# A change to a kernel

A Trainium2 kernel in Tile. Each change is traced through the code before it is run; then its result is given, and at the end why.

## The inputs

From the reference program:

~~~python
D_MODEL = 1024
BATCH = 1
SEQ = 256
DEPTH = 1
GMLP_WIDTH = D_MODEL
GMLP_GROUPS = 4
GMLP_CHUNK = 128
N_HEADS = 8
HEAD_DIM = D_MODEL // N_HEADS
ATTN_WIDTH = N_HEADS * HEAD_DIM
MOBA_BLOCK = 256
MOBA_TOPK = 3
MOBA_QCHUNK = 16
N_EXPERTS = 32
TOP_K = 4
D_EXPERT = D_MODEL
SWIGLU_LIMIT = 7.0
SWIGLU_ALPHA = 1.702
MOE_BLOCK = 256
LN_EPS = 1e-5
DEEPNORM_ALPHA = (2 * DEPTH) ** 0.25
DEEPNORM_BETA = (8 * DEPTH) ** -0.25
IN_SPLITS = (GMLP_WIDTH, GMLP_WIDTH, ATTN_WIDTH, ATTN_WIDTH, ATTN_WIDTH, D_MODEL, D_MODEL)
IN_COLS = sum(IN_SPLITS)
kernel_name = "hybrid_gmlp_moba_moe_deepnorm"
_drawn_inputs = setup_inputs
def setup_inputs(seed: int = 0) -> dict:
    key = jax.random.key(seed)
    ks = jax.random.split(key, 24)
    f32 = jnp.float32
    def nrm(k, shape, scale):
        return jax.random.normal(k, shape, f32) * scale
    D, L, E, F = D_MODEL, DEPTH, N_EXPERTS, D_EXPERT
    C, G = GMLP_CHUNK, GMLP_GROUPS
    return {
        "x": nrm(ks[0], (BATCH, SEQ, D), 1.0),
        "ln_in_g": 1.0 + nrm(ks[1], (D,), 0.02),
        "ln_in_b": nrm(ks[2], (D,), 0.02),
        "w_in": nrm(ks[3], (L, D, IN_COLS), D ** -0.5),
        "gmlp_ln_g": 1.0 + nrm(ks[4], (L, GMLP_WIDTH), 0.02),
        "gmlp_ln_b": nrm(ks[5], (L, GMLP_WIDTH), 0.02),
        "w_spatial": nrm(ks[6], (L, G, C, C), C ** -0.5),
        "b_spatial": 1.0 + nrm(ks[7], (L, G, C), 0.02),
        "w_branch_a": nrm(ks[8], (L, GMLP_WIDTH, D), GMLP_WIDTH ** -0.5),
        "w_branch_b": nrm(ks[9], (L, ATTN_WIDTH, D), ATTN_WIDTH ** -0.5),
        "w_out": nrm(ks[10], (L, D, D), DEEPNORM_BETA * D ** -0.5),
        "ln_mix_g": 1.0 + nrm(ks[11], (L, D), 0.02),
        "ln_mix_b": nrm(ks[12], (L, D), 0.02),
        "w_router": nrm(ks[13], (L, D, E), D ** -0.5),
        "b_router": nrm(ks[14], (L, E), 0.01),
        "w_up": nrm(ks[15], (L, E, D, 2 * F), D ** -0.5),
        "b_up": nrm(ks[16], (L, E, 2 * F), 0.01),
        "w_down": nrm(ks[17], (L, E, F, D), DEEPNORM_BETA * F ** -0.5),
        "b_down": nrm(ks[18], (L, E, D), 0.01),
        "ln_ffn_g": 1.0 + nrm(ks[19], (L, D), 0.02),
        "ln_ffn_b": nrm(ks[20], (L, D), 0.02),
    }
def setup_inputs(seed=0):
    import zlib
    import numpy as np
    out = dict(_drawn_inputs(seed))
    spreads = {}
    factors = {'gmlp_ln_g': 74.075,
     'gmlp_ln_b': 79.767,
     'b_spatial': 58.538,
     'b_router': 3.477,
     'b_up': 8.0,
     'b_down': 8.0,
     'ln_ffn_g': 23.04,
     'ln_ffn_b': 23.807}
    for name, (base, spread) in spreads.items():
        noise = np.random.default_rng([zlib.crc32(name.encode()), seed]).standard_normal(out[name].shape)
        drawn = base * np.exp(spread * noise) if base else spread * noise
        out[name] = __import__('jax').numpy.asarray(drawn.astype(out[name].dtype))
    for name, factor in factors.items():
        out[name] = (out[name] * factor).astype(out[name].dtype)
    return out
~~~

## The kernel

This version passes the check below. Parts that the changes do not touch are left out, as marked.

~~~python
from contextlib import ExitStack
import concourse.bass as bass
import concourse.tile as tile
from concourse import mybir
from concourse._compat import with_exitstack
FT = mybir.dt.float32
FR = mybir.dt.float32r
BF = mybir.dt.bfloat16
I32 = mybir.dt.int32
U32 = mybir.dt.uint32
AF = mybir.ActivationFunctionType
OP = mybir.AluOpType
AX = mybir.AxisListType
PSUM = bass.MemoryType.PSUM
P = 128
D = 1024
T = 2
NC = 8
H = 8
HD = 128
G = 4
NE = 32
TOPK = 4
CAP = 64
POOL_U = (0, 1, 3)
MS = {mybir.EngineType.PE}
STARTS = {mybir.EngineType.PE, mybir.EngineType.DVE, mybir.EngineType.Activation}
GRP = 4
NOV = 16
WIDE = (8, 20)
NV = NE + len(WIDE)
NB = NV + NOV
EPS = 1e-5
LIMIT = 7.0
SW_ALPHA = 1.702
ALPHA = 2.0 ** 0.25
@with_exitstack
def tile_kernel(ctx: ExitStack, tc: tile.TileContext, x, ln_in_g, ln_in_b, w_in, gmlp_ln_g, gmlp_ln_b,
# ... lines 39 to 41 left out
    keep = ctx.enter_context(tc.tile_pool(name="keep", bufs=1))
    ringp = ctx.enter_context(tc.tile_pool(name="ring", bufs=1))
    small = ctx.enter_context(tc.tile_pool(name="small", bufs=2))
    s1 = ExitStack()
    bank = {"pool": s1.enter_context(tc.tile_pool(name="psum1", bufs=1, space=PSUM)), "mm": 4, "tp": 2, "at": 2}
    def ps_mm():
        return bank["pool"].tile([P, 512], FT, name="mm", bufs=bank["mm"])
    def ps_tp():
        return bank["pool"].tile([P, 512], FT, name="tp", bufs=bank["tp"])
    def ps_at():
        return bank["pool"].tile([P, 512], FT, name="at", bufs=bank["at"])
    def bcast(src, n):
        return bass.AP(tensor=src.tensor, offset=src.offset, ap=[[0, P], [1, n]])
    x_t = x[0].rearrange("(t p) d -> p t d", p=P)
    out_t = out[0].rearrange("(t p) d -> p t d", p=P)
    R = [ringp.tile([P, 8192], FT, name=f"R{i}") for i in range(4)]
    xn = keep.tile([P, T, D], FT, name="xn")
    acc = keep.tile([P, T, D], FT, name="acc")
    for t in range(T):
        nc.sync.dma_start(xn[:, t], x_t[:, t])
    ident = keep.tile([P, P], FT, name="ident")
    nc.vector.memset(ident, 1.0)
    nc.gpsimd.affine_select(ident, ident, pattern=[[-1, P]], compare_op=OP.is_equal, fill=0.0, base=0,
                            channel_multiplier=1)
    mhalf = keep.tile([P, 1], FT, name="mhalf")
    nc.vector.memset(mhalf, -0.5)
    lnrow = keep.tile([2 * NC, P], FT, name="lnrow")
    nc.scalar.dma_start(lnrow[:NC], ln_in_g.rearrange("(c p) -> c p", p=P))
    nc.scalar.dma_start(lnrow[NC:], ln_in_b.rearrange("(c p) -> c p", p=P))
    lm = keep.tile([P, 2, NC], FT, name="lm")
    wr = keep.tile([P, NC, NE], FT, name="wr")
    rb = keep.tile([P, NE], FT, name="rb")
    bup = keep.tile([P, 512], FT, name="bup")
    def sub(r, lo, shape):
        n = shape[0] * shape[1] if len(shape) == 2 else shape[0]
        v = R[r][:, lo:lo + n]
        if len(shape) == 2:
            v = v.rearrange("p (a b) -> p a b", a=shape[0])
        return v
# ... lines 81 to 104 left out
    n_pieces = 2 * len(mats)
    def load_piece(i):
        src = mats[i // 2][:, (i % 2) * 512:(i % 2) * 512 + 512].rearrange("(c p) n -> p c n", p=P)
        dst = piece_v[i % 3]
        if i == 0:
            for j in range(4):
                nc.sync.dma_start(dst[:, 2 * j:2 * j + 2], src[:, 2 * j:2 * j + 2])
        else:
            nc.sync.dma_start(dst, src)
    wu = w_up[0].rearrange("e (p c) n -> e p (c n)", c=NC)
    wd = w_down[0].rearrange("e (p c) n -> e p (c n)", c=NC)
    block_pos = [p for p in range(NE) for _ in range(2 if p in WIDE else 1)]
    blocks = [[v for v in range(NV) if block_pos[v] == p] for p in range(NE)]
# ... lines 118 to 127 left out
    frees = {i: u for i, u in enumerate(uses) if u not in uses[i + 1:]}
    ring = {}
    expert_at = {0: 0, 1: 1}
    dyn = {}
    def load_next(slot):
        if len(ring) == len(order):
            return
        p, k = order[len(ring)]
        ring[p, k] = slot
        dst = R[slot]
        if p not in expert_at:
            expert_at[p] = nc.values_load(dyn["ids"][0:1, block_pos.index(p):block_pos.index(p) + 1],
                                          engines=[mybir.EngineType.SP], min_val=0, max_val=NE - 1)
        e = expert_at[p]
        row = (wd if k == "d" else wu)
        row = row[e] if isinstance(e, int) else row[bass.ds(e, 1)].rearrange("o p n -> (o p) n")
        src = row if k == "d" else row[:, 0:8192] if k == "a" else row[:, 8192:16384]
        if len(ring) == len(order):
            for j in range(4):
                nc.sync.dma_start(dst[:, j * 2048:(j + 1) * 2048], src[:, j * 2048:(j + 1) * 2048])
        else:
            nc.sync.dma_start(dst, src)
    for i in range(3):
        load_piece(i)
    sp1 = s1.enter_context(tc.tile_pool(name="s1", bufs=1))
# ... lines 153 to 163 left out
    mask1 = sp1.tile([P, 256], FT, name="mask1")
    nc.gpsimd.memset(mask1, 0.0)
    nc.gpsimd.affine_select(mask1, mask1, pattern=[[-1, 256]], compare_op=OP.is_ge, fill=-3.0e38, base=128,
                            channel_multiplier=1)
    hTh = sp1.tile([P, NC, 256], FR, name="hTh")
    hTl = sp1.tile([P, NC, 256], FR, name="hTl")
    yTh = sp1.tile([P, NC, 256], FR, name="yTh")
    yTl = sp1.tile([P, NC, 256], FR, name="yTl")
    def ln_stats(src):
        st = small.tile([P, 2, 6], FT, name="st")
        for j in range(2):
            nc.vector.bn_stats(st[:, j], src[:, j * 512:(j + 1) * 512])
        mv = small.tile([P, 4], FT, name="mv")
        nc.vector.bn_aggr(mv[:, 0:2], st)
        nc.vector.tensor_scalar(mv[:, 2:3], mv[:, 1:2], EPS, None, op0=OP.add)
        nc.gpsimd.tensor_tensor(mv[:, 3:4], mv[:, 2:3], mhalf, op=OP.pow)
        def finish(dst):
            nc.vector.tensor_scalar(dst, src, mv[:, 0:1], mv[:, 3:4], op0=OP.subtract, op1=OP.mult)
        return finish
    def ln_norm(src, dst):
        ln_stats(src)(dst)
    def split_psum(ps, hi, lo):
        nc.scalar.activation(hi, ps, AF.Copy)
        nc.vector.tensor_tensor(lo, ps, hi.bitcast(FT), op=OP.subtract)
    lnc = sp1.tile([P, 2, NC], FT, name="lnc")
    def first_T(j):
        ps = ps_tp() if j < 2 else ps_at()
# ... lines 191 to 201 left out
        nc.vector.tensor_tensor(hTl[:, 2 * j:2 * j + 2], tmp[:, o:o + 2], hTh[:, 2 * j:2 * j + 2].bitcast(FT),
                                op=OP.subtract)
    nc.gpsimd.affine_select(ws_raw, ws_raw, pattern=[[0, G], [-1, P]], compare_op=OP.is_ge, fill=0.0, base=0,
                            channel_multiplier=1)
    bsT = sp1.tile([P, G], FT, name="bsT")
    def spatial_prep():
        ps = ps_tp()
        for g in range(G):
            nc.tensor.transpose(ps[:, g * P:(g + 1) * P], ws_raw[:, g], ident)
        nc.scalar.activation(wsT, ps.rearrange("p (g s) -> p g s", g=G), AF.Copy)
        ps = ps_tp()
        nc.tensor.transpose(ps[:, :G], bs_raw, ident[:G, :G])
        nc.vector.tensor_copy(bsT, ps[:, :G])
    def to_T(src, dh, dl, halves=(0, 1)):
        for hf in halves:
            for t in range(T):
                ps = ps_tp()
                for i in range(4):
                    c = 4 * hf + i
                    nc.tensor.transpose(ps[:, i * P:(i + 1) * P], src[:, t, c * P:(c + 1) * P], ident)
                v = ps.rearrange("p (c q) -> p c q", c=4)
                split_psum(v, dh[:, 4 * hf:4 * hf + 4, t * P:(t + 1) * P], dl[:, 4 * hf:4 * hf + 4, t * P:(t + 1) * P])
    def gmlp_norm():
        for t in range(T):
            ln_norm(va[:, t], va[:, t])
            nc.gpsimd.tensor_tensor(va[:, t], va[:, t], gmlp_gb[:, 0], op=OP.mult)
            nc.gpsimd.tensor_tensor(va[:, t], va[:, t], gmlp_gb[:, 1], op=OP.add)
    def spatial():
# ... lines 230 to 241 left out
        to_T(ua, yTh, yTl)
    def qk_T(src, dst, hf):
        for j in range(2):
            ps = ps_tp()
            for i in range(2):
                hd = 4 * hf + 2 * j + i
                for t in range(T):
                    o = i * 256 + t * P
                    nc.tensor.transpose(ps[:, o:o + P], src[:, t, hd * HD:(hd + 1) * HD], ident)
            hd = 4 * hf + 2 * j
            nc.scalar.activation(dst[:, hd:hd + 2], ps.rearrange("p (h q) -> p h q", h=2), AF.Copy)
    nmax = sp1.tile([P, 2, H], FT, name="nmax")
    ssum = sp1.tile([P, 2, H], FT, name="ssum")
    srec = sp1.tile([P, 2, H], FT, name="srec")
    SCALE = HD ** -0.5
# ... lines 257 to 305 left out
    def split(u):
        if u >= len(units):
            return
        i, j = units[u]
        w = piece_v[i % 3][:, 2 * j:2 * j + 2]
        hi = sp1.tile([P, 2, 512], FR, name="whi", bufs=3)
        lo = sp1.tile([P, 2, 512], FR, name="wlo", bufs=3)
        nc.scalar.activation(hi, w, AF.Copy)
        eng = nc.gpsimd if u in POOL_U else nc.vector
        eng.tensor_tensor(lo, w, hi.bitcast(FT), op=OP.subtract)
        wsplit[u] = (hi, lo)
    def evac(i, ps):
        nm, hf = names[i // 2], i % 2
        s = slice(hf * 512, hf * 512 + 512)
        for t in range(T):
            p = ps[t]
            if nm == "va":
                nc.scalar.activation(va[:, t, s], p, AF.Gelu)
            elif nm == "ua":
                nc.scalar.activation(ua[:, t, s], p, AF.Gelu)
            elif nm == "q":
                nc.scalar.activation(q_s[:, t, s], p, AF.Copy)
            elif nm == "k":
                nc.scalar.activation(k_s[:, t, s], p, AF.Copy)
            elif nm == "v":
                nc.scalar.activation(v_s[:, t, s], p, AF.Copy)
            elif nm == "ga":
                nc.scalar.activation(G1[:, t, s], p, AF.Sigmoid)
            elif nm == "gb":
                nc.scalar.activation(G2[:, t, s], p, AF.Sigmoid)
            elif nm == "A":
                nc.vector.tensor_tensor(G1[:, t, s], p, G1[:, t, s], op=OP.mult)
            elif nm == "B":
                nc.vector.tensor_tensor(G2[:, t, s], p, G2[:, t, s], op=OP.mult)
                nc.vector.tensor_tensor(G1[:, t, s], G1[:, t, s], G2[:, t, s], op=OP.add)
            else:
                nc.vector.scalar_tensor_tensor(acc[:, t, s], acc[:, t, s], ALPHA, p, op0=OP.mult, op1=OP.add)
    LOOK = 2
    def product(i, first=None):
        a_h, a_l = {"A": (yTh, yTl), "B": (yTh, yTl)}.get(names[i // 2], (hTh, hTl))
        ps = [ps_mm(), ps_mm()]
        for j in range(4):
            u = 4 * i + j
            split(u + LOOK)
            if first and 0 < j < 3:
                first(j + 1)
            hi, lo = wsplit.pop(u)
            todo = [(k, cc, t) for cc in range(2) for t in range(T) for k in range(3)]
            for k, cc, t in sorted(todo, key=lambda q: q[0]) if first else todo:
                c = 2 * j + cc
                nc.tensor.matmul(ps[t], (a_l if k == 1 else a_h)[:, c, t * P:(t + 1) * P], (lo if k == 2 else hi)[:, cc],
                                 start=c == 0 and k == 0, stop=c == NC - 1 and k == 2)
        return ps
    with tc.manual_schedule(engines=STARTS):
        ps = ps_at()
# ... lines 361 to 371 left out
    for i in range(n_pieces):
        nm, hf = names[i // 2], i % 2
        ps = product(i) if i else ps0
        if i:
            evac(i, ps)
        else:
            for t in range(T):
                nc.gpsimd.tensor_tensor(acc[:, t], xn[:, t], lnin_gb[:, 0], op=OP.mult)
                nc.gpsimd.tensor_tensor(acc[:, t], acc[:, t], lnin_gb[:, 1], op=OP.add)
            spatial_prep()
        if i + 3 < n_pieces:
            load_piece(i + 3)
        if nm == "va" and hf == 1:
            gmlp_norm()
        if nm == "q":
# ... lines 387 to 393 left out
        if nm == "A" and hf == 1:
            attend()
            load_next(2)
            load_next(3)
        if nm == "B":
            to_T(G1, hTh, hTl, (hf,))
    load_next(0)
    s1.close()
    bank.update(pool=ctx.enter_context(tc.tile_pool(name="psum2", bufs=1, space=PSUM, reuse_waits="tile")), mm=5, tp=1)
    sp2 = ctx.enter_context(tc.tile_pool(name="s2", bufs=1, reuse_waits="tile"))
    xT = [sp2.tile([P, NC, GRP * CAP], FT, name=f"xT{i}") for i in range(2)]
    AA = sp2.tile([P, 2048], FT, name="AA")
    hT2 = AA.rearrange("p (c q) -> p c q", c=NC)
    g_bc = xT[1][:, 0:4].rearrange("p c q -> p (c q)")
    bd = xT[1][:NE + 1, 4:8].rearrange("p c q -> p (c q)")
    nc.gpsimd.dma_start(g_bc, bcast(ln_mix_g[0], D))
    nc.gpsimd.dma_start(bd[:NE], b_down[0])
    nc.gpsimd.dma_start(bd[NE:NE + 1], ln_mix_b)
    iota_e = sp2.tile([P, NE], FT, name="iota_e")
    nc.gpsimd.iota(iota_e, pattern=[[1, NE]], base=0, channel_multiplier=0, allow_small_or_imprecise_dtypes=True)
    iota_s = sp2.tile([P, P], FT, name="iota_s")
    nc.gpsimd.iota(iota_s.rearrange("p (a s) -> p a s", a=2), pattern=[[0, 2], [1, CAP]], base=1, channel_multiplier=0, allow_small_or_imprecise_dtypes=True)
    ones = sp2.tile([P, P], BF, name="ones")
    nc.vector.memset(ones, 1.0)
    before = sp2.tile([P, P], BF, name="before")
    nc.gpsimd.affine_select(before, ones, pattern=[[1, P]], compare_op=OP.is_gt, fill=0.0, base=0,
                            channel_multiplier=-1)
    iota_p = sp2.tile([P, 1], FT, name="iota_p")
    nc.gpsimd.iota(iota_p, pattern=[[0, 1]], base=0, channel_multiplier=1, allow_small_or_imprecise_dtypes=True)
    iota_pn = sp2.tile([P, 4], FT, name="iota_pn")
    nc.gpsimd.iota(iota_pn, pattern=[[-1, 4]], base=0, channel_multiplier=1, allow_small_or_imprecise_dtypes=True)
    onesf = sp2.tile([NE, P], FT, name="onesf")
    nc.vector.memset(onesf, 1.0)
    pos_of = sp2.tile([NE, NB], FT, name="pos_of")
    off = sp2.tile([NE, NB], FT, name="off")
    nc.vector.memset(off[:, :NV], 0.0)
    seconds = [block_pos.index(w) + 1 for w in WIDE]
    for i, (lo, hi) in enumerate(zip([0] + seconds, seconds + [NV])):
        nc.gpsimd.iota(pos_of[:, lo:hi], pattern=[[1, hi - lo]], base=lo - i, channel_multiplier=0,
                       allow_small_or_imprecise_dtypes=True)
    for v in seconds:
        nc.vector.memset(off[:, v:v + 1], float(CAP))
    nc.gpsimd.iota(pos_of[:, NV:], pattern=[[1, NOV]], base=0, channel_multiplier=0, allow_small_or_imprecise_dtypes=True)
    ps = ps_at()
    for c in range(NC):
        nc.tensor.matmul(ps[:, :NE], lm[:, 1, c:c + 1].to_broadcast([P, P]), wr[:, c], start=c == 0, stop=c == NC - 1)
    nc.vector.tensor_tensor(rb, ps[:, :NE], rb, op=OP.add)
    wrg = wr
    nc.vector.tensor_tensor(wrg, wr, lm[:, 0, :, None].to_broadcast([P, NC, NE]), op=OP.mult)
    gates = sp2.tile([P, T, NE + 1], FT, name="gates")
    nc.vector.memset(gates[:, :, NE], ALPHA)
    maskb = sp2.tile([P, T, NE], BF, name="maskb")
    rk = sp2.tile([P, T, NE], FT, name="rk")
    zn = xn
    for t in range(T):
        zp = zn[:, t].rearrange("p (c q) -> p q c", c=NC)
        st = small.tile([P, 2, 6], FT, name="st")
        for j in range(2):
            nc.vector.bn_stats(st[:, j], acc[:, t, j * 512:(j + 1) * 512])
        mv = small.tile([P, 4], FT, name="mv")
        nc.vector.bn_aggr(mv[:, 0:2], st)
        nc.vector.tensor_scalar(mv[:, 2:3], mv[:, 1:2], EPS, None, op0=OP.add)
        nc.gpsimd.tensor_tensor(mv[:, 3:4], mv[:, 2:3], mhalf, op=OP.pow)
        nc.vector.tensor_scalar(zp, acc[:, t].rearrange("p (q c) -> p q c", c=NC), mv[:, 0:1], mv[:, 3:4],
                                op0=OP.subtract, op1=OP.mult)
        for j in range(2):
            ps = ps_tp()
            for i in range(4):
                c = 4 * j + i
                nc.tensor.transpose(ps[:, i * P:(i + 1) * P], zn[:, t, c * P:(c + 1) * P], ident)
            nc.scalar.activation(hT2[:, 4 * j:4 * j + 4, t * P:(t + 1) * P], ps.rearrange("p (c q) -> p c q", c=4),
                                 AF.Copy)
        ps = ps_at()
        for c in range(NC):
            nc.tensor.matmul(ps[:, :NE], hT2[:, c, t * P:(t + 1) * P], wrg[:, c], start=c == 0, stop=c == NC - 1)
        lg = sp2.tile([P, NE], FT, name="lg", bufs=2)
        nc.vector.tensor_tensor(lg, ps[:, :NE], rb, op=OP.add)
        v8 = sp2.tile([P, 8], FT, name="v8", bufs=2)
        nc.vector.max(v8, lg)
        i8 = sp2.tile([P, 8], U32, name="i8", bufs=2)
        nc.vector.max_index(i8, v8, lg)
        i4 = sp2.tile([P, TOPK], FT, name="i4", bufs=2)
        nc.vector.tensor_copy(i4, i8[:, :TOPK])
        eq = sp2.tile([P, NE, TOPK], FT, name="eq", bufs=1)
        nc.vector.tensor_tensor(eq, iota_e[:, :, None].to_broadcast([P, NE, TOPK]),
                                i4[:, None, :].to_broadcast([P, NE, TOPK]), op=OP.is_equal)
        mk = sp2.tile([P, NE], FT, name="mk", bufs=2)
        nc.vector.tensor_reduce(mk, eq, axis=AX.X, op=OP.add)
        nc.vector.tensor_copy(maskb[:, t], mk)
        ps = ps_at()
        nc.tensor.matmul(ps[:, :NE], before, maskb[:, t], start=True, stop=t == 0)
        if t:
            nc.tensor.matmul(ps[:, :NE], ones, maskb[:, 0], start=False, stop=True)
        nc.vector.scalar_tensor_tensor(rk[:, t], ps[:, :NE], 1.0, mk, op0=OP.add, op1=OP.mult)
        nv = sp2.tile([P, 4], FT, name="nv", bufs=2)
        nc.vector.tensor_scalar(nv[:, 0:1], v8[:, 0:1], -1.0, None, op0=OP.mult)
        ex = sp2.tile([P, NE], FT, name="ex", bufs=1)
        nc.scalar.activation(ex, lg, AF.Exp, bias=nv[:, 0:1])
        nc.vector.scalar_tensor_tensor(ex, ex, 1.0, mk, op0=OP.mult, op1=OP.mult, accum_out=nv[:, 1:2])
        nc.vector.reciprocal(nv[:, 2:3], nv[:, 1:2])
        nc.vector.tensor_scalar(gates[:, t, :NE], ex, nv[:, 2:3], None, op0=OP.mult)
    def one_hot(rank_cols, n):
        pt = sp2.tile([P, T, GRP, P], FT, name="pt", bufs=2)
        for t in range(T):
            nc.vector.tensor_tensor(pt[:, t, :n], iota_s[:, None, :].to_broadcast([P, n, P]),
                                    rank_cols(t)[:, :, None].to_broadcast([P, n, P]), op=OP.is_equal)
        return pt
    def gather(pt, dst, n):
        w = n * CAP
        for j in range(4):
            ps = ps_at()
            for i in range(2):
                c = 2 * j + i
                for t in range(T):
                    nc.tensor.matmul(ps[:, i * w:(i + 1) * w], zn[:, t, c * P:(c + 1) * P], pt[:, t, :n, :CAP],
                                     start=t == 0, stop=t == T - 1)
            for i in range(2):
                c = 2 * j + i
                if i:
                    nc.vector.tensor_scalar(dst[:, c, :w], ps[:, i * w:(i + 1) * w], lm[:, 0, c:c + 1],
                                            lm[:, 1, c:c + 1], op0=OP.mult, op1=OP.add)
                else:
                    nc.scalar.activation(dst[:, c, :w], ps[:, i * w:(i + 1) * w], AF.Identity,
                                         scale=lm[:, 0, c:c + 1], bias=lm[:, 1, c:c + 1])
    def scatter_T(pt, i):
        ps = ps_at()
        for t in range(T):
            nc.tensor.transpose(ps[:, t * P:(t + 1) * P], pt[:, t, i], ident)
        qt = sp2.tile([P, T, P], FR, name="qt", bufs=2)
        nc.vector.tensor_copy(qt, ps[:, :T * P].rearrange("p (t q) -> p t q", t=T))
        return qt
    def up_bias(ps, sel):
        for h in range(2):
            for j in range(2):
                nc.tensor.matmul(ps[h][j * CAP:(j + 1) * CAP], sel(2 * j + h), bup, start=True, stop=False)
    def up_mm(ps, w, xs, c0, last, hooks=None):
        v = w.rearrange("p (c n) -> p c n", c=4)
        order = [(h, c) for h in range(2) for c in range(4)] if last else [(h, c) for c in range(4) for h in range(2)]
        for n, (h, c) in enumerate(order):
            for j in range(2):
                nc.tensor.matmul(ps[h][j * CAP:(j + 1) * CAP], xs[:, c0 + c],
                                 v[:, c, j * D + h * 512:j * D + h * 512 + 512], start=False,
                                 stop=last and c == 3)
            for f in (hooks or {}).get(n, []):
                f()
    def swiglu(ps, act):
        av = act.rearrange("p (c q) -> p q c", c=NC)
        for h in range(2):
            gg = sp2.tile([CAP, 512], FT, name="gg", bufs=2)
            sg = sp2.tile([CAP, 512], FT, name="sg", bufs=2)
            uu = av[:, h * 64:(h + 1) * 64]
            nc.vector.tensor_scalar(gg, ps[h][:CAP], LIMIT, None, op0=OP.min)
            nc.scalar.activation(sg, gg, AF.Sigmoid, scale=SW_ALPHA)
            nc.vector.tensor_scalar(uu, ps[h][CAP:].rearrange("p (q c) -> p q c", c=NC), LIMIT, -LIMIT, op0=OP.min,
                                    op1=OP.max)
            nc.gpsimd.tensor_tensor(gg, gg, sg, op=OP.mult)
            nc.vector.scalar_tensor_tensor(uu, uu, 1.0, gg.rearrange("p (q c) -> p q c", c=NC), op0=OP.add, op1=OP.mult)
    def act_T(act):
        ps = ps_tp()
        for c in range(NC):
            nc.tensor.transpose(ps[:, c * CAP:(c + 1) * CAP], act[:, c * P:(c + 1) * P], ident[:CAP, :CAP])
        at = sp2.tile([P, NC, CAP], FT, name="actT", bufs=2)
        nc.vector.tensor_copy(at, ps.rearrange("p (c q) -> p c q", c=NC))
        return at
    def down(at, w):
        py = ps_mm()
        v = w.rearrange("p (c n) -> p c n", c=NC)
        for c in range(NC):
            for j in range(2):
                nc.tensor.matmul(py[j * CAP:(j + 1) * CAP], at[:, c], v[:, c, j * 512:(j + 1) * 512], start=c == 0,
                                 stop=c == NC - 1)
        y = sp2.tile([P, 2, 512], FR, name="y", bufs=1)
        for j in range(2):
            a, b = (slice(0, CAP), slice(CAP, P)) if j == 0 else (slice(CAP, P), slice(0, CAP))
            nc.scalar.activation(y[a, j], py[a], AF.Copy)
            nc.vector.tensor_tensor(y[b, j], py[a], y[a, j].bitcast(FT), op=OP.subtract)
        return y
    def combine(y, qt, gate, ts=range(T)):
        for t in ts:
            for j in range(2):
                ps = ps_at()
                nc.tensor.matmul(ps, qt[:, t], y[:, j], start=True, stop=True)
                a = acc[:, t, j * 512:(j + 1) * 512]
                nc.vector.scalar_tensor_tensor(a, ps, gate(t), a, op0=OP.mult, op1=OP.add)
    tab = sp2.tile([P, 2 * T + 1, NB], FT, name="tab")
    ids = sp2.tile([P, NB], I32, name="ids")
    left = sp2.tile([P, 1], I32, name="left")
    sel = sp2.tile([P, NV, 4], FT, name="sel")
# ... lines 582 to 585 left out
    cm = sp2.tile([P, 48], FT, name="cm")
    perm = sp2.tile([NE, NB], FT, name="perm")
    shift = sp2.tile([NE, NB], FT, name="shift")
    nw = len(WIDE)
    def place_counts():
        ps = ps_at()
        for t in range(T):
            nc.tensor.matmul(ps[:, :NE], ones, maskb[:, t], start=t == 0, stop=t == T - 1)
        for t in range(T):
            nc.tensor.matmul(ps[:NE, NE:NE + 1], maskb[:, t], ones[:, 0:1], start=t == 0, stop=t == T - 1)
        nc.vector.tensor_copy(cm[:, :NE], ps[:, :NE])
        nc.vector.tensor_copy(cm[:NE, 40:41], ps[:NE, NE:NE + 1])
        nc.vector.memset(cm[:, 0:2], -1.0)
        v8 = sp2.tile([P, 8], FT, name="v8", bufs=2)
        nc.vector.max(v8, cm[:, :NE])
        i8 = sp2.tile([P, 8], U32, name="i8", bufs=2)
        nc.vector.max_index(i8, v8, cm[:, :NE])
        nc.vector.tensor_copy(cm[:, 32:32 + nw], i8[:, :nw])
        nc.vector.tensor_scalar(cm[:NE, 34:34 + nw], cm[:NE, 32:32 + nw], iota_p[:NE], None, op0=OP.is_equal)
        nc.vector.tensor_reduce(cm[:NE, 36:37], cm[:NE, 34:34 + nw], axis=AX.X, op=OP.add)
        nb = sp2.tile([NE, 2], BF, name="nb")
        nc.vector.tensor_scalar(nb[:, 0:1], cm[:NE, 36:37], -1.0, 1.0, op0=OP.mult, op1=OP.add)
        c = cm[:NE]
        nc.vector.scalar_tensor_tensor(c[:, 41:42], c[:, 36:37], -float(CAP), c[:, 40:41], op0=OP.mult, op1=OP.add)
        nc.vector.tensor_scalar(c[:, 38:39], c[:, 41:42], float(CAP), None, op0=OP.is_gt)
        for j in (2, 3):
            nc.vector.scalar_tensor_tensor(c[:, 38:39], c[:, 41:42], float(j * CAP), c[:, 38:39], op0=OP.is_gt, op1=OP.add)
        nc.vector.tensor_copy(nb[:, 1:2], c[:, 38:39])
        return nb
    def place_table(nb):
        c = cm[:NE]
        ps = ps_at()
        nc.tensor.matmul(ps[:NE, 0:2], before[:NE, :NE], nb, start=True, stop=True)
        nc.tensor.matmul(ps[:, 2:3], ones[:NE], nb[:, 1:2], start=True, stop=True)
        nc.vector.tensor_copy(left, ps[:, 2:3])
        nc.vector.tensor_copy(c[:, 42:44], ps[:NE, 0:2])
        nc.vector.tensor_copy(c[:, 44:45], c[:, 42:43])
        for i, w in enumerate(WIDE):
            nc.vector.scalar_tensor_tensor(c[:, 44:45], c[:, 42:43], float(w - i), c[:, 44:45], op0=OP.is_ge, op1=OP.add)
        nc.vector.tensor_tensor(c[:, 44:45], c[:, 44:45], nb[:, 0:1], op=OP.mult)
        for i, w in enumerate(WIDE):
            nc.vector.scalar_tensor_tensor(c[:, 44:45], c[:, 34 + i:35 + i], float(w), c[:, 44:45], op0=OP.mult, op1=OP.add)
        nc.vector.tensor_scalar(perm[:, :NV], pos_of[:, :NV], c[:, 44:45], None, op0=OP.is_equal)
        nc.vector.tensor_tensor(c[:, 45:46], c[:, 43:44], c[:, 38:39], op=OP.add)
        nc.vector.tensor_scalar(perm[:, NV:], pos_of[:, NV:], c[:, 45:46], None, op0=OP.is_lt)
        nc.vector.scalar_tensor_tensor(perm[:, NV:], pos_of[:, NV:], c[:, 43:44], perm[:, NV:], op0=OP.is_ge, op1=OP.mult)
        nc.vector.tensor_tensor(c[:, 46:47], c[:, 36:37], c[:, 43:44], op=OP.subtract)
        nc.vector.tensor_scalar(c[:, 46:47], c[:, 46:47], 1.0, float(CAP), op0=OP.add, op1=OP.mult)
        nc.vector.tensor_scalar(off[:, NV:], pos_of[:, NV:], float(CAP), c[:, 46:47], op0=OP.mult, op1=OP.add)
        nc.vector.scalar_tensor_tensor(shift, off, -1.0, perm, op0=OP.mult, op1=OP.mult)
        ps = ps_at()
        for t in range(T):
            nc.tensor.matmul(ps[:, t * 64:t * 64 + NB], rkT[:, t], perm, start=True, stop=False)
            nc.tensor.matmul(ps[:, t * 64:t * 64 + NB], onesf, shift, start=False, stop=True)
            nc.tensor.matmul(ps[:, (T + t) * 64:(T + t) * 64 + NB], gT[:NE, t], perm, start=True, stop=True)
        nc.tensor.matmul(ps[:, 2 * T * 64:2 * T * 64 + NB], iota_p[:NE].to_broadcast([NE, P]), perm, start=True, stop=True)
        nc.vector.tensor_copy(tab, ps[:, :(2 * T + 1) * 64].rearrange("p (a b) -> p a b", b=64)[:, :, :NB])
        nc.vector.tensor_copy(ids, tab[:, 2 * T])
        e4 = sp2.tile([P, NV], FT, name="e4")
        nc.vector.tensor_scalar(e4, tab[:, 2 * T, :NV], 4.0, None, op0=OP.mult)
        nc.vector.tensor_tensor(sel, iota_pn[:, None, :].to_broadcast([P, NV, 4]),
                                e4[:, :, None].to_broadcast([P, NV, 4]), op=OP.is_equal)
    def residual():
        for t in range(T):
            nc.gpsimd.tensor_tensor(acc[:, t].rearrange("p (q c) -> p q c", c=NC),
                                    zn[:, t].rearrange("p (c q) -> p q c", c=NC),
                                    g_bc.rearrange("p (q c) -> p q c", c=NC), op=OP.mult)
            for j in range(2):
                ps = ps_at()
                nc.tensor.matmul(ps, gT[:, t], bd[:, j * 512:(j + 1) * 512], start=True, stop=True)
                a = acc[:, t, j * 512:(j + 1) * 512]
                nc.vector.scalar_tensor_tensor(a, a, ALPHA, ps, op0=OP.mult, op1=OP.add)
    groups = [(0, 2)] + [(v, v + GRP) for v in range(2, NV, GRP)]
    group_of = {v: g for g, (lo, hi) in enumerate(groups) for v in range(lo, hi)}
    pts = {}
    def gather_group(g):
        lo, hi = groups[g]
        cols = (lambda t: rk[:, t, lo:hi]) if g == 0 else (lambda t: tab[:, t, lo:hi])
        pts[g] = one_hot(cols, hi - lo)
        gather(pts[g], xT[g % 2], hi - lo)
    ups, acts, actTs, qts, downs = {}, {}, {}, {}, {}
    def gate(v):
        return (lambda t: gates[:, t, v:v + 1]) if v < 2 else (lambda t: tab[:, T + t, v:v + 1])
    def add_half(v, t):
        combine(downs[v], qts[v], gate(v), [t])
    def turn(v):
        actTs[v] = act_T(acts.pop(v))
    def step(kind, v):
        p = block_pos[v]
        if kind == "a":
            g = group_of[v]
            i = v - groups[g][0]
            xs = xT[g % 2][:, :, i * CAP:(i + 1) * CAP]
            ups[v] = ([ps_mm(), ps_mm()], xs)
            if v < 2:
                up_bias(ups[v][0], lambda n: ident[:, 4 * v + n:4 * v + n + 1].to_broadcast([P, CAP]))
            else:
                up_bias(ups[v][0], lambda n: sel[:, v, n:n + 1].to_broadcast([P, CAP]))
            hooks = {}
            if p and p < NE - 1 and v == blocks[p][-1]:
                for n, u in zip((5, 7), blocks[p - 1]):
                    hooks[n] = [lambda u=u: turn(u)]
            up_mm(ups[v][0], R[ring[p, "a"]], xs, 0, False, hooks)
        elif kind == "b":
            ps, xs = ups.pop(v)
            hooks = {}
            for n, u in zip((1, 4), list(downs)):
                hooks.setdefault(n + 1, []).append(lambda u=u: add_half(u, 0))
                hooks.setdefault(n + 2, []).append(lambda u=u: (add_half(u, 1), downs.pop(u)))
            up_mm(ps, R[ring[p, "b"]], xs, 4, True, hooks)
            acts[v] = AA[:CAP, (v % 2) * D:(v % 2) * D + D]
            swiglu(ps, acts[v])
        else:
            if v in acts:
                turn(v)
            g = group_of[v]
            qts[v] = scatter_T(pts[g], v - groups[g][0])
            downs[v] = down(actTs.pop(v), R[ring[p, "d"]])
    with tc.manual_schedule(engines=MS):
        load_next(1)
        ps = ps_tp()
        for t in range(T):
            nc.tensor.transpose(ps[:NE + 1, t * P:(t + 1) * P], gates[:, t], ident)
            nc.tensor.transpose(ps[:NE, (T + t) * P:(T + t + 1) * P], rk[:, t], ident)
        nb = place_counts()
        gather_group(0)
        nc.scalar.activation(gT, ps[:NE + 1, :T * P].rearrange("p (t q) -> p t q", t=T), AF.Copy)
        nc.scalar.activation(rkT, ps[:NE, T * P:2 * T * P].rearrange("p (t q) -> p t q", t=T), AF.Copy)
        for i, (kind, v) in enumerate(steps):
            step(kind, v)
            if i == 0:
                place_table(nb)
                residual()
            if i in frees:
                load_next(ring[frees[i]])
            if kind == "d" and v < NV - 2:
                g = group_of[v + 1]
                if v + 1 == groups[g][0] + 1 and g + 1 < len(groups):
# ... lines 724 to 732 left out
    with tc.For_i(0, n_left) as i:
        cur = sp2.tile([P, 2 * T + 1, 1], FT, name="cur")
        nc.vector.tensor_copy(cur, tab[:, :, bass.ds(i + NV, 1)])
        idx = sp2.tile([P, 1], I32, name="idx")
# ... lines 737 to 742 left out
        e4 = sp2.tile([P, 1], FT, name="e4l")
        nc.vector.tensor_scalar(e4, cur[:, 2 * T], 4.0, None, op0=OP.mult)
        sl = sp2.tile([P, 4], FT, name="sl")
        nc.vector.tensor_scalar(sl, iota_pn, e4, None, op0=OP.is_equal)
        pt = one_hot(lambda t: cur[:, t], 1)
        xs = xT[0][:, :, :CAP]
        gather(pt, xs, 1)
        ps = [ps_mm(), ps_mm()]
# ... lines 751 to 762 left out
_INS = ['x', 'ln_in_g', 'ln_in_b', 'w_in', 'gmlp_ln_g', 'gmlp_ln_b', 'w_spatial', 'b_spatial', 'w_branch_a',
        'w_branch_b', 'w_out', 'ln_mix_g', 'ln_mix_b', 'w_router', 'b_router', 'w_up', 'b_up', 'w_down', 'b_down',
        'ln_ffn_g', 'ln_ffn_b']
_OUTS = [((1, 256, 1024), 'float32')]
def kernel(**inputs):
# ... lines 768 to 774 left out
    for name in _INS:
        a = _np.ascontiguousarray(inputs[name])
        arrays[f"in_{name}_dram"] = a
        args.append(nc.dram_tensor(f"in_{name}_dram", a.shape, _mybir.dt.from_np(a.dtype), kind="ExternalInput").ap())
    for i, (shape, dtype) in enumerate(_OUTS):
        dt = _mybir.dt.from_np(_np.dtype(dtype))
        args.append(nc.dram_tensor(f"out_{i}_dram", shape, dt, kind="ExternalOutput").ap())
# ... lines 782 to 787 left out
~~~

## The check

Each version is built for the chip and then run in the instruction-level simulator with its race detector on. The run must end, and the outputs must be finite and agree with the reference within bounds. A version can fail by a data race, a semaphore race, a deadlock, NaN or inf, wrong values, a read of memory that it has not written, or a refusal by the build. The simulator fills memory that was never written with NaN and refuses most reads of bytes that still belong to an earlier tile. Tile gives a tile its slot at its first write; tiles of one tag take their slots in the order in which the code first writes them, while other ready work may be reordered; a deadlock over slots is found when the kernel is built.

## Change 1, to the kernel above

~~~diff
--- before.py
+++ after.py
@@ -204,6 +204,41 @@
     nc.gpsimd.affine_select(ws_raw, ws_raw, pattern=[[0, G], [-1, P]], compare_op=OP.is_ge, fill=0.0, base=0,
                             channel_multiplier=1)
     bsT = sp1.tile([P, G], FT, name="bsT")
+    def constants():
+        iota_e = keep.tile([P, NE], FT, name="iota_e")
+        nc.gpsimd.iota(iota_e, pattern=[[1, NE]], base=0, channel_multiplier=0, allow_small_or_imprecise_dtypes=True)
+        iota_s = keep.tile([P, P], FT, name="iota_s")
+        nc.gpsimd.iota(iota_s.rearrange("p (a s) -> p a s", a=2), pattern=[[0, 2], [1, CAP]], base=1, channel_multiplier=0, allow_small_or_imprecise_dtypes=True)
+        ones = keep.tile([P, P], BF, name="ones")
+        nc.vector.memset(ones, 1.0)
+        before = keep.tile([P, P], BF, name="before")
+        nc.gpsimd.affine_select(before, ones, pattern=[[1, P]], compare_op=OP.is_gt, fill=0.0, base=0,
+                                channel_multiplier=-1)
+        iota_p = keep.tile([P, 1], FT, name="iota_p")
+        nc.gpsimd.iota(iota_p, pattern=[[0, 1]], base=0, channel_multiplier=1, allow_small_or_imprecise_dtypes=True)
+        iota_pn = keep.tile([P, 4], FT, name="iota_pn")
+        nc.gpsimd.iota(iota_pn, pattern=[[-1, 4]], base=0, channel_multiplier=1, allow_small_or_imprecise_dtypes=True)
+        onesf = keep.tile([NE, P], FT, name="onesf")
+        nc.vector.memset(onesf, 1.0)
+        pos_of = keep.tile([NE, NB], FT, name="pos_of")
+        off = keep.tile([NE, NB], FT, name="off")
+        nc.vector.memset(off[:, :NV], 0.0)
+        seconds = [block_pos.index(w) + 1 for w in WIDE]
+        for i, (lo, hi) in enumerate(zip([0] + seconds, seconds + [NV])):
+            nc.gpsimd.iota(pos_of[:, lo:hi], pattern=[[1, hi - lo]], base=lo - i, channel_multiplier=0,
+                           allow_small_or_imprecise_dtypes=True)
+        for v in seconds:
+            nc.vector.memset(off[:, v:v + 1], float(CAP))
+        nc.gpsimd.iota(pos_of[:, NV:], pattern=[[1, NOV]], base=0, channel_multiplier=0, allow_small_or_imprecise_dtypes=True)
+        return iota_e, iota_s, ones, before, iota_p, iota_pn, onesf, pos_of, off
+    def router_prep():
+        ps = ps_at()
+        for c in range(NC):
+            nc.tensor.matmul(ps[:, :NE], lm[:, 1, c:c + 1].to_broadcast([P, P]), wr[:, c], start=c == 0, stop=c == NC - 1)
+        nc.vector.tensor_tensor(rb, ps[:, :NE], rb, op=OP.add)
+        wrg = wr
+        nc.vector.tensor_tensor(wrg, wr, lm[:, 0, :, None].to_broadcast([P, NC, NE]), op=OP.mult)
+        return wrg
     def spatial_prep():
         ps = ps_tp()
         for g in range(G):
@@ -314,10 +349,10 @@
         eng = nc.gpsimd if u in POOL_U else nc.vector
         eng.tensor_tensor(lo, w, hi.bitcast(FT), op=OP.subtract)
         wsplit[u] = (hi, lo)
-    def evac(i, ps):
+    def evac(i, ps, ts=range(T)):
         nm, hf = names[i // 2], i % 2
         s = slice(hf * 512, hf * 512 + 512)
-        for t in range(T):
+        for t in ts:
             p = ps[t]
             if nm == "va":
                 nc.scalar.activation(va[:, t, s], p, AF.Gelu)
@@ -372,13 +407,20 @@
     for i in range(n_pieces):
         nm, hf = names[i // 2], i % 2
         ps = product(i) if i else ps0
-        if i:
+        if 0 < i < n_pieces - 1:
             evac(i, ps)
-        else:
+        if i == n_pieces - 2:
+            z_st = [small.tile([P, 2, 6], FT, name="st") for _ in range(T)]
+            for t in range(T):
+                nc.vector.bn_stats(z_st[t][:, 0], acc[:, t, :512])
+        if i == 0:
             for t in range(T):
                 nc.gpsimd.tensor_tensor(acc[:, t], xn[:, t], lnin_gb[:, 0], op=OP.mult)
                 nc.gpsimd.tensor_tensor(acc[:, t], acc[:, t], lnin_gb[:, 1], op=OP.add)
             spatial_prep()
+            iota_e, iota_s, ones, before, iota_p, iota_pn, onesf, pos_of, off = constants()
+        if i == 4:
+            wrg = router_prep()
         if i + 3 < n_pieces:
             load_piece(i + 3)
         if nm == "va" and hf == 1:
@@ -397,7 +439,19 @@
             load_next(3)
         if nm == "B":
             to_T(G1, hTh, hTl, (hf,))
+    def z_stats(t):
+        evac(n_pieces - 1, ps, [t])
+        st = z_st[t]
+        nc.vector.bn_stats(st[:, 1], acc[:, t, 512:])
+        mv = small.tile([P, 4], FT, name="mv")
+        nc.vector.bn_aggr(mv[:, 0:2], st)
+        nc.vector.tensor_scalar(mv[:, 2:3], mv[:, 1:2], EPS, None, op0=OP.add)
+        nc.gpsimd.tensor_tensor(mv[:, 3:4], mv[:, 2:3], mhalf, op=OP.pow)
+        return mv
+    with tc.manual_schedule(engines=STARTS):
+        mvs = [z_stats(t) for t in range(T)]
     load_next(0)
+    load_next(1)
     s1.close()
     bank.update(pool=ctx.enter_context(tc.tile_pool(name="psum2", bufs=1, space=PSUM, reuse_waits="tile")), mm=5, tp=1)
     sp2 = ctx.enter_context(tc.tile_pool(name="s2", bufs=1, reuse_waits="tile"))
@@ -409,98 +463,17 @@
     nc.gpsimd.dma_start(g_bc, bcast(ln_mix_g[0], D))
     nc.gpsimd.dma_start(bd[:NE], b_down[0])
     nc.gpsimd.dma_start(bd[NE:NE + 1], ln_mix_b)
-    iota_e = sp2.tile([P, NE], FT, name="iota_e")
-    nc.gpsimd.iota(iota_e, pattern=[[1, NE]], base=0, channel_multiplier=0, allow_small_or_imprecise_dtypes=True)
-    iota_s = sp2.tile([P, P], FT, name="iota_s")
-    nc.gpsimd.iota(iota_s.rearrange("p (a s) -> p a s", a=2), pattern=[[0, 2], [1, CAP]], base=1, channel_multiplier=0, allow_small_or_imprecise_dtypes=True)
-    ones = sp2.tile([P, P], BF, name="ones")
-    nc.vector.memset(ones, 1.0)
-    before = sp2.tile([P, P], BF, name="before")
-    nc.gpsimd.affine_select(before, ones, pattern=[[1, P]], compare_op=OP.is_gt, fill=0.0, base=0,
-                            channel_multiplier=-1)
-    iota_p = sp2.tile([P, 1], FT, name="iota_p")
-    nc.gpsimd.iota(iota_p, pattern=[[0, 1]], base=0, channel_multiplier=1, allow_small_or_imprecise_dtypes=True)
-    iota_pn = sp2.tile([P, 4], FT, name="iota_pn")
-    nc.gpsimd.iota(iota_pn, pattern=[[-1, 4]], base=0, channel_multiplier=1, allow_small_or_imprecise_dtypes=True)
-    onesf = sp2.tile([NE, P], FT, name="onesf")
-    nc.vector.memset(onesf, 1.0)
-    pos_of = sp2.tile([NE, NB], FT, name="pos_of")
-    off = sp2.tile([NE, NB], FT, name="off")
-    nc.vector.memset(off[:, :NV], 0.0)
-    seconds = [block_pos.index(w) + 1 for w in WIDE]
-    for i, (lo, hi) in enumerate(zip([0] + seconds, seconds + [NV])):
-        nc.gpsimd.iota(pos_of[:, lo:hi], pattern=[[1, hi - lo]], base=lo - i, channel_multiplier=0,
-                       allow_small_or_imprecise_dtypes=True)
-    for v in seconds:
-        nc.vector.memset(off[:, v:v + 1], float(CAP))
-    nc.gpsimd.iota(pos_of[:, NV:], pattern=[[1, NOV]], base=0, channel_multiplier=0, allow_small_or_imprecise_dtypes=True)
-    ps = ps_at()
-    for c in range(NC):
-        nc.tensor.matmul(ps[:, :NE], lm[:, 1, c:c + 1].to_broadcast([P, P]), wr[:, c], start=c == 0, stop=c == NC - 1)
-    nc.vector.tensor_tensor(rb, ps[:, :NE], rb, op=OP.add)
-    wrg = wr
-    nc.vector.tensor_tensor(wrg, wr, lm[:, 0, :, None].to_broadcast([P, NC, NE]), op=OP.mult)
     gates = sp2.tile([P, T, NE + 1], FT, name="gates")
     nc.vector.memset(gates[:, :, NE], ALPHA)
-    maskb = sp2.tile([P, T, NE], BF, name="maskb")
-    rk = sp2.tile([P, T, NE], FT, name="rk")
-    zn = xn
-    for t in range(T):
-        zp = zn[:, t].rearrange("p (c q) -> p q c", c=NC)
-        st = small.tile([P, 2, 6], FT, name="st")
-        for j in range(2):
-            nc.vector.bn_stats(st[:, j], acc[:, t, j * 512:(j + 1) * 512])
-        mv = small.tile([P, 4], FT, name="mv")
-        nc.vector.bn_aggr(mv[:, 0:2], st)
-        nc.vector.tensor_scalar(mv[:, 2:3], mv[:, 1:2], EPS, None, op0=OP.add)
-        nc.gpsimd.tensor_tensor(mv[:, 3:4], mv[:, 2:3], mhalf, op=OP.pow)
-        nc.vector.tensor_scalar(zp, acc[:, t].rearrange("p (q c) -> p q c", c=NC), mv[:, 0:1], mv[:, 3:4],
-                                op0=OP.subtract, op1=OP.mult)
-        for j in range(2):
-            ps = ps_tp()
-            for i in range(4):
-                c = 4 * j + i
-                nc.tensor.transpose(ps[:, i * P:(i + 1) * P], zn[:, t, c * P:(c + 1) * P], ident)
-            nc.scalar.activation(hT2[:, 4 * j:4 * j + 4, t * P:(t + 1) * P], ps.rearrange("p (c q) -> p c q", c=4),
-                                 AF.Copy)
-        ps = ps_at()
-        for c in range(NC):
-            nc.tensor.matmul(ps[:, :NE], hT2[:, c, t * P:(t + 1) * P], wrg[:, c], start=c == 0, stop=c == NC - 1)
-        lg = sp2.tile([P, NE], FT, name="lg", bufs=2)
-        nc.vector.tensor_tensor(lg, ps[:, :NE], rb, op=OP.add)
-        v8 = sp2.tile([P, 8], FT, name="v8", bufs=2)
-        nc.vector.max(v8, lg)
-        i8 = sp2.tile([P, 8], U32, name="i8", bufs=2)
-        nc.vector.max_index(i8, v8, lg)
-        i4 = sp2.tile([P, TOPK], FT, name="i4", bufs=2)
-        nc.vector.tensor_copy(i4, i8[:, :TOPK])
-        eq = sp2.tile([P, NE, TOPK], FT, name="eq", bufs=1)
-        nc.vector.tensor_tensor(eq, iota_e[:, :, None].to_broadcast([P, NE, TOPK]),
-                                i4[:, None, :].to_broadcast([P, NE, TOPK]), op=OP.is_equal)
-        mk = sp2.tile([P, NE], FT, name="mk", bufs=2)
-        nc.vector.tensor_reduce(mk, eq, axis=AX.X, op=OP.add)
-        nc.vector.tensor_copy(maskb[:, t], mk)
-        ps = ps_at()
-        nc.tensor.matmul(ps[:, :NE], before, maskb[:, t], start=True, stop=t == 0)
-        if t:
-            nc.tensor.matmul(ps[:, :NE], ones, maskb[:, 0], start=False, stop=True)
-        nc.vector.scalar_tensor_tensor(rk[:, t], ps[:, :NE], 1.0, mk, op0=OP.add, op1=OP.mult)
-        nv = sp2.tile([P, 4], FT, name="nv", bufs=2)
-        nc.vector.tensor_scalar(nv[:, 0:1], v8[:, 0:1], -1.0, None, op0=OP.mult)
-        ex = sp2.tile([P, NE], FT, name="ex", bufs=1)
-        nc.scalar.activation(ex, lg, AF.Exp, bias=nv[:, 0:1])
-        nc.vector.scalar_tensor_tensor(ex, ex, 1.0, mk, op0=OP.mult, op1=OP.mult, accum_out=nv[:, 1:2])
-        nc.vector.reciprocal(nv[:, 2:3], nv[:, 1:2])
-        nc.vector.tensor_scalar(gates[:, t, :NE], ex, nv[:, 2:3], None, op0=OP.mult)
     def one_hot(rank_cols, n):
         pt = sp2.tile([P, T, GRP, P], FT, name="pt", bufs=2)
         for t in range(T):
             nc.vector.tensor_tensor(pt[:, t, :n], iota_s[:, None, :].to_broadcast([P, n, P]),
                                     rank_cols(t)[:, :, None].to_broadcast([P, n, P]), op=OP.is_equal)
         return pt
-    def gather(pt, dst, n):
+    def gather(pt, dst, n, js=range(4)):
         w = n * CAP
-        for j in range(4):
+        for j in js:
             ps = ps_at()
             for i in range(2):
                 c = 2 * j + i
@@ -658,11 +631,12 @@
     groups = [(0, 2)] + [(v, v + GRP) for v in range(2, NV, GRP)]
     group_of = {v: g for g, (lo, hi) in enumerate(groups) for v in range(lo, hi)}
     pts = {}
-    def gather_group(g):
+    def gather_group(g, js=range(4)):
         lo, hi = groups[g]
-        cols = (lambda t: rk[:, t, lo:hi]) if g == 0 else (lambda t: tab[:, t, lo:hi])
-        pts[g] = one_hot(cols, hi - lo)
-        gather(pts[g], xT[g % 2], hi - lo)
+        if g not in pts:
+            cols = (lambda t: rk[:, t, lo:hi]) if g == 0 else (lambda t: tab[:, t, lo:hi])
+            pts[g] = one_hot(cols, hi - lo)
+        gather(pts[g], xT[g % 2], hi - lo, js)
     ups, acts, actTs, qts, downs = {}, {}, {}, {}, {}
     def gate(v):
         return (lambda t: gates[:, t, v:v + 1]) if v < 2 else (lambda t: tab[:, T + t, v:v + 1])
@@ -670,22 +644,26 @@
         combine(downs[v], qts[v], gate(v), [t])
     def turn(v):
         actTs[v] = act_T(acts.pop(v))
+    def start_up(v):
+        g = group_of[v]
+        i = v - groups[g][0]
+        ups[v] = ([ps_mm(), ps_mm()], xT[g % 2][:, :, i * CAP:(i + 1) * CAP])
+        if v < 2:
+            up_bias(ups[v][0], lambda n: ident[:, 4 * v + n:4 * v + n + 1].to_broadcast([P, CAP]))
+        else:
+            up_bias(ups[v][0], lambda n: sel[:, v, n:n + 1].to_broadcast([P, CAP]))
+    def finish_up(v):
+        p = block_pos[v]
+        hooks = {}
+        if p and p < NE - 1 and v == blocks[p][-1]:
+            for n, u in zip((5, 7), blocks[p - 1]):
+                hooks[n] = [lambda u=u: turn(u)]
+        up_mm(ups[v][0], R[ring[p, "a"]], ups[v][1], 0, False, hooks)
     def step(kind, v):
         p = block_pos[v]
         if kind == "a":
-            g = group_of[v]
-            i = v - groups[g][0]
-            xs = xT[g % 2][:, :, i * CAP:(i + 1) * CAP]
-            ups[v] = ([ps_mm(), ps_mm()], xs)
-            if v < 2:
-                up_bias(ups[v][0], lambda n: ident[:, 4 * v + n:4 * v + n + 1].to_broadcast([P, CAP]))
-            else:
-                up_bias(ups[v][0], lambda n: sel[:, v, n:n + 1].to_broadcast([P, CAP]))
-            hooks = {}
-            if p and p < NE - 1 and v == blocks[p][-1]:
-                for n, u in zip((5, 7), blocks[p - 1]):
-                    hooks[n] = [lambda u=u: turn(u)]
-            up_mm(ups[v][0], R[ring[p, "a"]], xs, 0, False, hooks)
+            start_up(v)
+            finish_up(v)
         elif kind == "b":
             ps, xs = ups.pop(v)
             hooks = {}
@@ -701,21 +679,82 @@
             g = group_of[v]
             qts[v] = scatter_T(pts[g], v - groups[g][0])
             downs[v] = down(actTs.pop(v), R[ring[p, "d"]])
+    maskb = sp2.tile([P, T, NE], BF, name="maskb")
+    rk = sp2.tile([P, T, NE], FT, name="rk")
+    zn = xn
+    with tc.manual_schedule(engines=STARTS):
+        ups0 = start_up(0)
+        for t in range(T):
+            nc.vector.tensor_scalar(zn[:, t].rearrange("p (c q) -> p q c", c=NC),
+                                    acc[:, t].rearrange("p (q c) -> p q c", c=NC), mvs[t][:, 0:1], mvs[t][:, 3:4],
+                                    op0=OP.subtract, op1=OP.mult)
+        logit_ps = []
+        for t in range(T):
+            halves = [(ps_tp if t == 0 else ps_at)(), (ps_at if t == 0 else ps_mm)()]
+            for j in range(2):
+                for i in range(4):
+                    c = 4 * j + i
+                    nc.tensor.transpose(halves[j][:, i * P:(i + 1) * P], zn[:, t, c * P:(c + 1) * P], ident)
+                dst = hT2[:, 4 * j:4 * j + 4, t * P:(t + 1) * P]
+                src = halves[j].rearrange("p (c q) -> p c q", c=4)
+                if j:
+                    nc.vector.tensor_copy(dst, src)
+                else:
+                    nc.scalar.activation(dst, src, AF.Copy)
+        picks = []
+        for t in range(T):
+            ps = ps_mm()
+            for c in range(NC):
+                nc.tensor.matmul(ps[:, :NE], hT2[:, c, t * P:(t + 1) * P], wrg[:, c], start=c == 0, stop=c == NC - 1)
+            lg = sp2.tile([P, NE], FT, name="lg", bufs=2)
+            nc.vector.tensor_tensor(lg, ps[:, :NE], rb, op=OP.add)
+            v8 = sp2.tile([P, 8], FT, name="v8", bufs=2)
+            nc.vector.max(v8, lg)
+            i8 = sp2.tile([P, 8], U32, name="i8", bufs=2)
+            nc.vector.max_index(i8, v8, lg)
+            i4 = sp2.tile([P, TOPK], FT, name="i4", bufs=2)
+            nc.vector.tensor_copy(i4, i8[:, :TOPK])
+            eq = sp2.tile([P, NE, TOPK], FT, name="eq", bufs=1)
+            nc.vector.tensor_tensor(eq, iota_e[:, :, None].to_broadcast([P, NE, TOPK]),
+                                    i4[:, None, :].to_broadcast([P, NE, TOPK]), op=OP.is_equal)
+            with nc.allow_low_precision(reason="zeros and ones"):
+                nc.vector.tensor_reduce(maskb[:, t], eq, axis=AX.X, op=OP.add)
+            picks.append((ps, lg, v8))
+        for t in range(T):
+            ps = picks[t][0][:, NE:2 * NE]
+            nc.tensor.matmul(ps, before, maskb[:, t], start=True, stop=t == 0)
+            if t:
+                nc.tensor.matmul(ps, ones, maskb[:, 0], start=False, stop=True)
+            nc.vector.scalar_tensor_tensor(rk[:, t], ps, 1.0, maskb[:, t], op0=OP.add, op1=OP.mult)
+        gather_group(0, range(2))
+        finish_up(0)
+        gather_group(0, range(2, 4))
+        for t in range(T):
+            _, lg, v8 = picks[t]
+            nv = sp2.tile([P, 4], FT, name="nv", bufs=2)
+            nc.vector.tensor_scalar(nv[:, 0:1], v8[:, 0:1], -1.0, None, op0=OP.mult)
+            ex = sp2.tile([P, NE], FT, name="ex", bufs=1)
+            nc.scalar.activation(ex, lg, AF.Exp, bias=nv[:, 0:1])
+            nc.vector.scalar_tensor_tensor(ex, ex, 1.0, maskb[:, t], op0=OP.mult, op1=OP.mult, accum_out=nv[:, 1:2])
+            nc.vector.reciprocal(nv[:, 2:3], nv[:, 1:2])
+            nc.vector.tensor_scalar(gates[:, t, :NE], ex, nv[:, 2:3], None, op0=OP.mult)
+        nb = place_counts()
     with tc.manual_schedule(engines=MS):
-        load_next(1)
+        load_next(ring[frees[0]])
+        step("b", 0)
         ps = ps_tp()
         for t in range(T):
             nc.tensor.transpose(ps[:NE + 1, t * P:(t + 1) * P], gates[:, t], ident)
             nc.tensor.transpose(ps[:NE, (T + t) * P:(T + t + 1) * P], rk[:, t], ident)
-        nb = place_counts()
-        gather_group(0)
         nc.scalar.activation(gT, ps[:NE + 1, :T * P].rearrange("p (t q) -> p t q", t=T), AF.Copy)
         nc.scalar.activation(rkT, ps[:NE, T * P:2 * T * P].rearrange("p (t q) -> p t q", t=T), AF.Copy)
+        place_table(nb)
+        load_next(ring[frees[1]])
+        residual()
         for i, (kind, v) in enumerate(steps):
+            if i < 2:
+                continue
             step(kind, v)
-            if i == 0:
-                place_table(nb)
-                residual()
             if i in frees:
                 load_next(ring[frees[i]])
             if kind == "d" and v < NV - 2:
~~~

### Trace

1. Hunks in order.
 - `constants()`: iotas, `ones`, `before`, `onesf`, `pos_of`, `off` go from `sp2` to `keep`. `router_prep()` uses one `at` bank, `lm`, `wr`, `rb`.
 - `evac` gains `ts`.
 - Piece loop: the last piece is not evacuated there. `z_st` takes two `st` slots. `constants()` runs at i=0, `router_prep()` at i=4.
 - `z_stats` evacuates the last piece and fills `mv`. `load_next(1)` moves before `s1.close()`.
 - The old constants and routing loop go. `gather` and `gather_group` take `js`.
 - Step "a" becomes `start_up` plus `finish_up`.
 - A new STARTS block holds routing, gather, gates and `place_counts`. The MS block starts with `step("b", 0)`, and its loop skips i<2.

2. Space in phase 1, bytes per partition, tiles padded to 32.
 - R is 4*32768 = 131072; `xn`+`acc` is 16384.
 - `ident`, `mhalf`, `lnrow`, `lm`, `wr`, `rb`, `bup` are 512+32+512+64+1024+128+2048 = 4320.
 - Printed `s1` tiles: `mask1` 1024, hT/yT 32768, `lnc` 64, `bsT` 32, the three softmax tiles 192, `whi`+`wlo` 24576, total 58656. `small` is 2*64+2*32 = 192.
 - The sum is 210624. NV=34 and NB=50 give 200-byte rows, padded to 224. The additions are 128+512+256+256+32+32+512+224+224 = 2176, giving 212800.
 - The Trainium skill (SBUF) puts usable space at about 208 KiB, which is 212992. Almost nothing remains by this count. Whether `ws_raw`, `bs_raw`, `wsT` and the attention tiles are views of R or separate tiles is in lines left out, so the full total cannot be formed. This remains an open risk. In phase 2 the same tiles only change pool.

3. Do the constants survive with all names? `constants()` returns nine names in the order unpacked. `seconds` becomes local, and no printed later line uses it. `off[:, NV:]` is still written in `place_table` before `shift` reads `off`; the memset and the two CAP columns cover `off[:, :NV]`. `affine_select` reads `ones` after its memset. Those uses are covered.

4. Are `lm`, `wr`, `rb` written before i=4? All three are `keep` tiles allocated at the top. Their loads are in lines left out, so neither an early nor a late load can be claimed. `wrg = wr` is scaled once, after the bias matmuls read unscaled `wr`; the tracked WAR holds that order. The later reader receives the returned `wrg`.

5. The tail of the piece loop. `names[i // 2]` for the last two pieces reaches the `else` branch of `evac`. At i=n_pieces-2, columns 0..511 of `acc` are finished for t=0 and t=1, then `bn_stats(z_st[t][:, 0], acc[:, t, :512])` reads them. Could another `st` claim a slot before `z_stats`? The only printed allocator, `ln_stats`, runs in `gmlp_norm` at "va". Two slots serve two held tiles. `z_stats` writes `st[:, 1]` after evacuating half 1 of the same t, so `bn_aggr` sees both halves.

6. Which `ps` does `z_stats` close over? The outer `ps` was last bound to `product(i)` at the final i, and `z_stats` runs before the next rebinding. Its two mm banks belong to `psum1`, read before `s1.close()`. `mv` tiles number two, with bufs=2, and are consumed by the `zn` writes. The pow on Pool feeds no later DVE instruction within `z_stats`, so DVE proceeds to t=1 without a cycle.

7. Weight loads. Slots 2, 3, 0, 1 are loaded in the same sequence as before. `load_next(1)` writes tile R[1], whose phase-1 readers were issued earlier and are tracked. The fifth load now precedes `place_table`. Does it need `ids`? `expert_at` holds 0 and 1, which supply six (expert, part) entries; the exact `order` is left out. Each a must precede its b, and b its d; the printed hook in a(p) turns block p-1. A fifth entry of expert 2 would need a2 ahead of two of the first six. The sixth load comes after `place_table`, so `ids` is written by then. No contrary line is printed.

8. PSUM banks in the STARTS block, mm=5, tp=1, at=2.
 - `start_up(0)` takes mm 0 and 1.
 - t=0 takes tp 0 and at 0; t=1 takes at 1 and mm 2.
 - The picks take mm 3 and mm 4. None of the five mm tiles requires another to be released.
 - The first gather takes at 0 after the DVE copy of t=0, j=1, and at 1 after the ACT copy of t=1, j=0. Both copies stand earlier in their engines' orders.
 - `down(0)` takes the sixth mm, reusing bank 0, which `swiglu` has read.
 No cycle over slots appears.

9. Does a second group in a pick bank destroy the logits? `ps = picks[t][0][:, NE:2 * NE]` starts with start=True. The Trainium skill (PSUM) says that this clears bits of the whole bank, not data. The logits group had stopped at c=7, and `lg` was read before `maskb[:, t]` exists, on which the matmul depends. For t=1 the `ones` matmul accumulates on columns whose bits the `before` matmul just set. The sum is intact.

10. The opened up-projection: mm 0 and 1 get `up_bias` early; each start=True covers quadrants 0-1 or 2-3, separately for j=0 and j=1. No other tile shares those banks, so the later start=False matmuls add to the bias. `ups0` is None, but `ups[0]` is what `finish_up(0)` reads.

11. Split gather. `range(2)` writes c=0..3 of xT[0]; `finish_up(0)` reads `xs[:, c0 + c]` for 0..3. `range(2, 4)` writes c=4..7, read by `step("b", 0)` with c0=4. `pts[0]` is built once. At "d" with v=0, group 1 is not yet in `pts`; a middle group such as 4 likewise gets a new one-hot, and with `js` left at its default all four j run.

12. Operands. `tensor_reduce` writes BF16 counts 0 or 1 inside `allow_low_precision`, exact. `maskb[:, t]` replaces `mk` as an SBUF input beside one PSUM input, legal by the Trainium skill's one-PSUM-input rule for VectorE. `tensor_copy(dst, src)` with j=1 reads PSUM and writes fp32 SBUF.

13. Rotation. `v8` of t=0 and t=1 stay live until both `nv` reads; the third `v8`, in `place_counts`, follows them on DVE. `i8` was consumed by `i4`. `ex` with bufs=1 makes ACT at t=1 wait for the DVE product and gate write of t=0, already earlier in DVE order.

14. Aliases. `AA` holds `hT2` until the logits matmuls; `swiglu` writes AA[:64, 0:1024] in step b0, after them with tracked dependence. xT[1] holds `g_bc` and `bd`; `residual()` reads them before group 1's gather. `residual` overwrites `acc` only after `zn` consumed it, and no `combine` precedes it, since `downs` is empty at b0.

15. Skipped trips: i=0 is a0 and i=1 is taken as b0; `steps` is left out, though frees[0] and frees[1] are both served by hand. The last trips are unchanged. The tp tile of `gates` and `rk` transposes is drained by the two ACT copies before the first `act_T`.

16. Weighing: no printed access is unordered or uninitialised. The riskiest new access is the reuse of the pick bank, closed by `lg` feeding `maskb[:, t]` before the start=True matmul. The main residual doubt is phase-1 space, a build refusal, followed by the unseen load positions of `wr` and `lm`. The forecast is a pass.

Verdict before the run: it passes the check (chance of passing: 74 in 100).

### Result

The version passed the check.

## Why change 1 passed

A near version read memory that it had not written, or went out of bounds:

~~~text
RuntimeError: Attempt to read data for sbuf tensor ids_1893 (id: 213) accessed memory that's potentially conflicting with
  - yTl_115 (line 171, id: 23)
~~~

From that version to this one (the hunks that bear on the fault; 3 others are left out):

~~~diff
--- before.py
+++ after.py
@@ -744,5 +743,4 @@
         load_next(ring[frees[0]])
         step("b", 0)
-        load_next(ring[frees[1]])
         ps = ps_tp()
         for t in range(T):
@@ -752,4 +750,5 @@
         nc.scalar.activation(rkT, ps[:NE, T * P:2 * T * P].rearrange("p (t q) -> p t q", t=T), AF.Copy)
         place_table(nb)
+        load_next(ring[frees[1]])
         residual()
         for i, (kind, v) in enumerate(steps):
~~~

The easiest place to break is `load_next(ring[frees[1]])`, the sixth call. For an expert not yet in `expert_at`, `load_next` runs `nc.values_load(dyn["ids"]...)`. `expert_at` starts with experts 0 and 1 only. The one printed writer of `ids` is `nc.vector.tensor_copy(ids, tab[:, 2 * T])` in `place_table`. The passing version calls `place_table(nb)` and then `load_next(ring[frees[1]])`.

The near version made that call right after `step("b", 0)`, before `place_table(nb)`. Its message names a read of `ids_1893` on bytes conflicting with `yTl_115`: `ids`, an `sp2` tile, had not been written, and its bytes still counted as `yTl`'s from the closed `s1` pool. A tile gets its slot at its first write. The message names no instruction. That the sixth load is the reader follows from the order of the lines: the fifth, `load_next(ring[frees[0]])`, precedes `place_table` in both versions, and this one passes.

Three other hunks between the two versions are not printed, and no run isolates them from this one; the message names `ids`, which the printed hunk concerns. The deciding rule, that the write of a value must precede its read in the code, comes from the code and the stated check. The order of `order` is not printed, but the two runs fix it enough: the fifth load needs no `ids`, the sixth does.

On a chip. No chip run of this version is shown, and a pass in the simulator leaves that open.

The trace in hindsight. The forecast was right. Step 7 decided it: "The sixth load comes after `place_table`, so `ids` is written by then." The near run shows that this was the live risk, though step 16 ranked the pick bank first.

Step 1 is false in "The MS block starts with `step("b", 0)`": its first line is `load_next(ring[frees[0]])`, the fifth load, and `step("b", 0)` follows. Nothing later in the trace rests on that.

Step 8 is false in "`down(0)` takes the sixth mm": the hook in `finish_up(1)` turns block 0, popping `acts[0]`, so the "a" step of block 1 must come before `down(0)`; `start_up(1)` takes the sixth and seventh mm tiles. The conclusion stands.

The byte sum in step 2 recounts to 212800, against about 208 KiB; the build settles that phase 1 fits. The pass also settles step 4's doubt about the loads of `wr` and `lm`, which are in left-out lines. Steps 7 and 15 rested partly on the unseen `order` and `steps`.

To carry over. When a prefetch whose address is loaded from a computed table is hoisted, count the calls and find the first that needs the table. That call must stay after the table's write in the code.
